# A change to a kernel

A Trainium2 kernel in Tile for eight cores. Each change is traced through the code before it is run; then its result is given, and at the end why.

## The inputs

From the reference program:

~~~python
D_MODEL = 1024
BATCH = 1
SEQ = 2048
DEPTH = 1
N_META = 16
SWA_HEADS = 8
SWA_KV_HEADS = 2
SWA_HEAD_DIM = 64
SWA_WIDTH = SWA_HEADS * SWA_HEAD_DIM
SWA_KV_WIDTH = SWA_KV_HEADS * SWA_HEAD_DIM
WINDOW = 128
GLA_HEADS = 4
GLA_WIDTH = D_MODEL - SWA_WIDTH
GLA_V_DIM = GLA_WIDTH // GLA_HEADS
GLA_K_DIM = GLA_V_DIM // 2
GLA_K_WIDTH = GLA_HEADS * GLA_K_DIM
GLA_GATE_RANK = 16
GLA_TAU = 16.0
GLA_CHUNK = 64
D_FF = ((8 * D_MODEL + 3 * 256 - 1) // (3 * 256)) * 256
LN_EPS = 1e-5
RMS_EPS = 1e-6
ALPHA = (2.0 * DEPTH) ** 0.25
BETA = (8.0 * DEPTH) ** -0.25
IN_SPLITS = (SWA_WIDTH, SWA_KV_WIDTH, SWA_KV_WIDTH,
             GLA_K_WIDTH, GLA_K_WIDTH, GLA_WIDTH,
             GLA_WIDTH, GLA_GATE_RANK)
D_IN = int(sum(IN_SPLITS))
NEG_INF = -1e30
kernel_name = "hymba_gla_swa_sink_alibi_deepnorm"
_drawn_inputs = setup_float32
def setup_float32(seed: int = 0) -> dict:
    key = jax.random.key(0)
    ks = jax.random.split(key, 20)
    f32 = jnp.float32
    nrm = lambda k, shape, s: jax.random.normal(k, shape, dtype=f32) * s
    col_scale = np.ones((D_IN,), dtype=np.float32)
    off = np.concatenate([[0], np.cumsum(IN_SPLITS)])
    col_scale[off[2]:off[3]] = BETA
    col_scale[off[5]:off[6]] = BETA
    return {
        "x": nrm(ks[0], (BATCH, SEQ, D_MODEL), 1.0),
        "meta_tokens": nrm(ks[1], (N_META, D_MODEL), 1.0),
        "ln_in_g": 1.0 + nrm(ks[2], (D_MODEL,), 0.02),
        "ln_in_b": nrm(ks[3], (D_MODEL,), 0.02),
        "w_in": nrm(ks[4], (DEPTH, D_MODEL, D_IN), D_MODEL ** -0.5) * jnp.asarray(col_scale),
        "b_in": nrm(ks[5], (DEPTH, D_IN), 0.02),
        "w_gate_lr2": nrm(ks[6], (DEPTH, GLA_GATE_RANK, GLA_K_WIDTH), GLA_GATE_RANK ** -0.5),
        "b_gate_lr2": nrm(ks[7], (DEPTH, GLA_K_WIDTH), 0.1),
        "attn_sinks": nrm(ks[8], (DEPTH, SWA_HEADS), 0.5),
        "gla_norm_g": 1.0 + nrm(ks[9], (DEPTH, GLA_V_DIM), 0.02),
        "w_out": nrm(ks[10], (DEPTH, D_MODEL, D_MODEL), BETA * D_MODEL ** -0.5),
        "ln1_g": 1.0 + nrm(ks[11], (DEPTH, D_MODEL), 0.02),
        "ln1_b": nrm(ks[12], (DEPTH, D_MODEL), 0.02),
        "w_ffn_gate": nrm(ks[13], (DEPTH, D_MODEL, D_FF), D_MODEL ** -0.5),
        "w_ffn_up": nrm(ks[14], (DEPTH, D_MODEL, D_FF), D_MODEL ** -0.5),
        "w_ffn_down": nrm(ks[15], (DEPTH, D_FF, D_MODEL), BETA * D_FF ** -0.5),
        "ln2_g": 1.0 + nrm(ks[16], (DEPTH, D_MODEL), 0.02),
        "ln2_b": nrm(ks[17], (DEPTH, D_MODEL), 0.02),
    }
def setup_float32(seed=0):
    import zlib
    import numpy as np
    out = dict(_drawn_inputs(seed))
    spreads = {}
    factors = {'meta_tokens': 3.889,
     'b_in': 4.463,
     'b_gate_lr2': 5.816,
     'attn_sinks': 8.0,
     'gla_norm_g': 8.0,
     'ln1_g': 2.723,
     'ln1_b': 2.767,
     'ln2_g': 2.86,
     'ln2_b': 2.874}
    for name, (base, spread) in spreads.items():
        noise = np.random.default_rng([zlib.crc32(name.encode()), seed]).standard_normal(out[name].shape)
        drawn = base * np.exp(spread * noise) if base else spread * noise
        out[name] = __import__('jax').numpy.asarray(drawn.astype(out[name].dtype))
    for name, factor in factors.items():
        out[name] = (out[name] * factor).astype(out[name].dtype)
    return out
def setup_inputs():
    return {k: jnp.asarray(v).astype(jnp.bfloat16) for k, v in setup_float32(0).items()}
~~~

## The kernel

This version passes the check below. Parts that the changes do not touch are left out, as marked.

~~~python
import numpy as np
import concourse.bass as bass
import concourse.tile as tile
from concourse import mybir
from concourse.libnrt import PhysicalAddress, get_dma_mask_from_physical, logical_to_physical_core_id
FP32 = mybir.dt.float32
BF16 = mybir.dt.bfloat16
AF = mybir.ActivationFunctionType
ALU = mybir.AluOpType
AX = mybir.AxisListType
ALPHA = 2.0 ** 0.25
LN_EPS = 1e-5
RMS_EPS = 1e-6
TAU = 16.0
# ... lines 15 to 17 left out
def kernel(tc, ins, outs):
# ... lines 19 to 21 left out
    b_in = ins["b_in"]
# ... lines 23 to 30 left out
    with ExitStack() as st:
        const = st.enter_context(tc.sbuf_pool(name="const", bufs=1))
# ... lines 33 to 39 left out
        h1T = const.tile([128, 8, 256], BF16, name="h1T")
        mix = st.enter_context(ExitStack())
        act = mix.enter_context(tc.sbuf_pool(name="act", bufs=1))
        wk = mix.enter_context(tc.sbuf_pool(name="wk", bufs=2))
        def mm_ps(name="mm"):
            return ps.tile([128, 512], FP32, name=name, tag="mm", bufs=6)
        def tp_ps(name="tp"):
            return ps.tile([128, 1024], BF16, name=name, tag="tp", bufs=2)
        ACTF = nc.scalar.activation
        man = ExitStack()
        man.enter_context(tc.manual_schedule(engines={ET.PE, ET.Activation, ET.DVE, ET.Pool}))
        every = act.tile([128, 8, 260], BF16, name="every")
        ccs = ExitStack()
        cc1 = ccs.enter_context(tc.collective(replica_groups=GROUPS, shared_outs=[every[:]], sems=1))
        warm = const.tile([128, 1], FP32, name="warm")
        nc.vector.memset(warm[:], 0.0)
        wz = const.tile([128, 512], BF16, name="wz")
        nc.vector.memset(wz[:], 0.0)
# ... lines 58 to 63 stand in the diff
        nc.vector.memset(neghalf[:], -0.5)
        vs = act.tile([128, 3, 2, 65], BF16, name="vs")
        nc.vector.memset(vs[:], 1.0)
        ad = [act.tile([128, 2, 2, 128], BF16, name=f"ad{hh}") for hh in range(2)]
        for hh in range(2):
            nc.vector.memset(ad[hh][64:128, :, :, 0:64], 0.0)
        sbd = act.tile([128, 2, 2, 128], BF16, name="sbd")
# ... lines 71 to 76 left out
        xm = act.tile([16, 1024], BF16, name="xm")
        xh = act.tile([128, 1024], BF16, name="xh")
# ... lines 79 to 82 left out
        nc.sync.dma_start(out=xh[:], in_=x[0, bass.ds(halo_off, 128), :])
        tab = const.tile([128, 16], FP32, name="tab")
        nc.sync.dma_start(out=tab[:], in_=table_d[bass.ds(pid, 1), :].to_broadcast([128, 16]))
        def rows(t, r0, n, src, eng=None):
            (eng or nc.scalar).dma_start(out=t[r0:r0 + n, :], in_=src.rearrange("(a p) -> a p", p=128))
        nc.scalar.dma_start(out=xm[:], in_=ins["meta_tokens"][:, :])
        rows(vra, 0, 8, ins["ln_in_g"][:])
# ... lines 90 to 95 stand in the diff
        def load_wi(a, b):
            nc.sync.dma_start(out=wi[:, :, a:b], in_=w_in_v[:, :, a:b])
# ... lines 98 to 110 stand in the diff
        nc.sync.dma_start(out=wo[:], in_=w_out.rearrange("(k p) c -> p k c", p=128))
        wgu = []
        wgu_src = [ins[nm][0].rearrange("(k p) f -> p k f", p=128) for nm in ("w_ffn_gate", "w_ffn_up")]
        def load_gu(c, t):
# ... lines 115 to 118 left out
        def gu_tile(name="wgu"):
            return wts.tile([128, 2, 8, 256], BF16, name=name, tag="wgu", bufs=4)
        for c in range(4):
            load_gu(c, gu_tile())
        g2 = const.tile([128, 1024], BF16, name="g2")
        b2 = const.tile([128, 1024], BF16, name="b2")
        nc.sync.dma_start(out=g2[:], in_=ins["ln2_g"][0:1, :].to_broadcast([128, 1024]))
        nc.sync.dma_start(out=b2[:], in_=ins["ln2_b"][0:1, :].to_broadcast([128, 1024]))
# ... lines 127 to 136 stand in the diff
        meta_o = (128, 0)
        for blk in range(2):
            p0, p1 = prev_c[blk]
            nc.gpsimd.iota(dist[:, blk, p0:p1], pattern=[[-1, 128]], base=128, channel_multiplier=1,
                           allow_small_or_imprecise_dtypes=True)
            nc.gpsimd.affine_select(out=dist[:, blk, p0:p1], in_=dist[:, blk, p0:p1], compare_op=ALU.is_gt,
                                    fill=1e30, base=0, pattern=[[1, 128]], channel_multiplier=-1)
# ... lines 144 to 146 left out
            nc.gpsimd.affine_select(out=dist[:, blk, c0:c1], in_=dist[:, blk, c0:c1], compare_op=ALU.is_ge,
                                    fill=1e30, base=0, pattern=[[-1, 128]], channel_multiplier=1)
# ... lines 149 to 152 left out
        bias = const.tile([128, 2, 8, 274], FP32, name="bias")
        def bias_mul(h, eng):
            if eng == 0:
                nc.vector.tensor_scalar(out=bias[:, :, h, :], in0=dist[:], scalar1=-(2.0 ** -(h + 1)), scalar2=None, op0=ALU.mult)
            else:
                nc.scalar.mul(out=bias[:, :, h, :], in_=dist[:], mul=-(2.0 ** -(h + 1)))
# ... lines 159 to 166 stand in the diff
        def pow_rs(rs, n=1):
            nc.gpsimd.tensor_tensor(out=rs, in0=rs, in1=neghalf[0:rs.shape[0], 0:n], op=ALU.pow)
        def ln_stats_dve(srcs, p, eps):
            stt = wk.tile([128, 2, 6], FP32, name="stt", tag="stt", bufs=4)
            for jj in range(2):
                nc.vector.bn_stats(out=stt[0:p, jj, :], in_=srcs[jj])
            mv = wk.tile([128, 2], FP32, name="mv", tag="mv", bufs=4)
            nc.vector.bn_aggr(out=mv[0:p, :], in_=stt[0:p].rearrange("p a b -> p (a b)"))
            rs = wk.tile([128, 1], FP32, name="rs", tag="rs", bufs=4)
            nc.vector.tensor_scalar(out=rs[0:p], in0=mv[0:p, 1:2], scalar1=eps, scalar2=None, op0=ALU.add)
            pow_rs(rs[0:p])
            return mv, rs
        pts = [act.tile([128, 274, 8], BF16, name=f"pt{b}") for b in range(2)]
        junk_v = pts[1][:].rearrange("p k h -> p (k h)")[:, 0:1024]
        def sums_act(src, p):
            mv = wk.tile([128, 2], FP32, name="mva", tag="mva", bufs=3)
            ACTF(out=junk_v[0:p], in_=src, func=AF.Identity, scale=1.0 / 1024, accum_out=mv[0:p, 0:1])
            ACTF(out=junk_v[0:p], in_=src, func=AF.Square, scale=1.0 / 32, accum_out=mv[0:p, 1:2])
            return mv
        def sums_fin(mv, p, eps):
            sq = wk.tile([128, 1], FP32, name="sq", tag="sq", bufs=3)
            nc.vector.tensor_tensor(out=sq[0:p], in0=mv[0:p, 0:1], in1=mv[0:p, 0:1], op=ALU.mult)
            rs = wk.tile([128, 1], FP32, name="rsa", tag="rsa", bufs=3)
            nc.vector.scalar_tensor_tensor(out=rs[0:p], in0=mv[0:p, 1:2], scalar=eps, in1=sq[0:p], op0=ALU.add, op1=ALU.subtract)
            pow_rs(rs[0:p])
            return rs
        def ln_apply(src, p, mv, rs):
            nc.vector.tensor_scalar(out=src, in0=src, scalar1=mv[0:p, 0:1], scalar2=rs[0:p, :],
                                    op0=ALU.subtract, op1=ALU.mult)
        def evac_affine(eng, out_ap, in_ap, g_ap, b_ap):
            if eng == 0:
                nc.vector.tensor_scalar(out=out_ap, in0=in_ap, scalar1=g_ap, scalar2=b_ap,
                                        op0=ALU.mult, op1=ALU.add)
            else:
                ACTF(out=out_ap, in_=in_ap, func=AF.Identity, bias=b_ap, scale=g_ap)
# ... lines 202 to 242 stand in the diff
            p = mm_ps()
            n = r1 - r0
            for k in KO:
                nc.tensor.matmul(p[0:m, 0:n], lhsT=wi[:, k, cols:cols + m], rhs=hT[:, k, r0:r1],
                                 start=(k == 0), stop=(k == 7))
# ... lines 248 to 257 stand in the diff
            if eng == 0:
                nc.vector.tensor_scalar(out=qT[:, t, :], in0=p[:, 0:256], scalar1=col(V_Q + t), scalar2=0.125,
                                        op0=ALU.add, op1=ALU.mult)
            else:
                ACTF(out=qT[:, t, :], in_=p[:, 0:256], func=AF.Identity, scale=0.125, bias=vce[:, t:t + 1])
        q_proj(0, 1)
        q_proj(1, 0)
        tpx = [tp_ps("tp_aux").rearrange("p (k c) -> p k c", k=4) for _ in range(2)]
        for k in range(8):
            nc.tensor.transpose(tpx[k // 4][:, k % 4, 128:144], xm[:, k * 128:(k + 1) * 128], ident[0:16, 0:16])
        for k in range(8):
            nc.tensor.transpose(tpx[k // 4][:, k % 4, 0:128], xh[:, k * 128:(k + 1) * 128], ident[:])
        for k in KO:
# ... lines 271 to 277 stand in the diff
        nc.gpsimd.tensor_scalar(out=nslp[:], in0=nsl[:], scalar1=tab[:, 0:1], scalar2=None, op0=ALU.mult)
        halo_m = const.tile([128, 1], FP32, name="halo_m")
        nc.gpsimd.tensor_scalar(out=halo_m[:], in0=tab[:, 1:2], scalar1=-1.0, scalar2=None, op0=ALU.mult)
        def bias_fix(h0, h1):
            nc.vector.tensor_scalar(out=bias[:, 0, h0:h1, 0:128], in0=bias[:, 0, h0:h1, 0:128],
                                    scalar1=halo_m[:], scalar2=None, op0=ALU.add)
            for blk in range(2):
                m0 = meta_o[blk]
# ... lines 286 to 291 stand in the diff
        p = projT(2304, 128, 402, m=16)
        glT = act.tile([16, 274], BF16, name="glT")
        nc.vector.tensor_scalar(out=glT[:], in0=p[0:16, 0:274], scalar1=col(V_GL, 0, 16), scalar2=None, op0=ALU.add)
        kT = act.tile([128, 2, 402], BF16, name="kT")
        p = projT(512, 0, 402)
# ... lines 297 to 301 left out
        cs = act.tile([128, 2, 274], FP32, name="cs")
        for ct in range(2):
# ... lines 304 to 318 left out
        b128 = act.tile([128, 2, 2], FP32, name="b128")
        for par in range(2):
# ... lines 321 to 323 left out
        dms = []
        for ct in range(2):
# ... lines 326 to 330 left out
            dm = wk.tile([128, 4, 64], FP32, name="dm", tag="dm")
            nc.gpsimd.tensor_tensor(out=dm[:], in0=bc, in1=rf[:].to_broadcast([128, 4, 64]), op=ALU.subtract)
            nc.gpsimd.tensor_scalar(out=dm[:], in0=dm[:], scalar1=85.0 * TAU, scalar2=-85.0 * TAU, op0=ALU.min, op1=ALU.max)
            d1 = wk.tile([128, 2, 2, 64], FP32, name="d1", tag="d1")
# ... lines 335 to 339 left out
        def score(blk, h):
            kc = (0, 128)[blk]
            jq, par, g = h // 2, h % 2, h // 4
# ... lines 343 to 350 left out
        def scores(blk, g):
            for h in range(4 * g, 4 * g + 4):
                score(blk, h)
        at = {}
        def at_m(blk):
            m0 = meta_o[blk]
            tpm = tp_ps("tpm")
            nc.tensor.transpose(tpm[:, 0:128], pts[blk][:, m0:m0 + 16, :].rearrange("p k h -> p (k h)"), ident[:])
            ptm = wk.tile([128, 128], BF16, name="ptm", tag="ptm")
            ACTF(out=ptm[:], in_=tpm[:, 0:128], func=AF.Copy)
            at[blk, "m"] = ptm
            at[blk, "o"] = wk.tile([128, 512], BF16, name="osb", tag="osb")
        def chunks(blk):
            return (((0, 128), 0), ((146, 274), 1)) if blk == 0 else (((18, 146), 1), ((146, 274), 2))
        def at_t(blk, g):
            P = pts[blk]
            tpa = tp_ps("tpa")
            for ci, ((c0, c1), _) in enumerate(chunks(blk)):
                for t in range(4):
                    nc.tensor.transpose(tpa[:, ci * 512 + t * 128:ci * 512 + (t + 1) * 128], P[:, c0:c1, g * 4 + t], ident[:])
            pta = wk.tile([128, 2, 512], BF16, name="pta", tag="pta", bufs=2)
            if g == 0:
                nc.vector.tensor_copy(out=pta[:].rearrange("p a b -> p (a b)"), in_=tpa[:])
            else:
                nc.scalar.copy(out=pta[:].rearrange("p a b -> p (a b)"), in_=tpa[:])
            at[blk, g] = pta
        def at_v(blk, g):
            pta, ptm, osb, P, m0 = at[blk, g], at[blk, "m"], at[blk, "o"], pts[blk], meta_o[blk]
            o_ps = mm_ps("o_ps")
            for t in range(4):
                for ci in range(2):
                    nc.tensor.matmul(o_ps[:, t * 65:(t + 1) * 65], lhsT=pta[:, ci, t * 128:(t + 1) * 128],
                                     rhs=vs[:, chunks(blk)[ci][1], g, :], start=(t == 0 and ci == 0), stop=False, skip_group_check=True)
            nc.tensor.matmul(o_ps[:, 0:260], lhsT=ptm[:], rhs=vbd[:, g * 4:(g + 1) * 4, :].rearrange("p h d -> p (h d)"),
                             start=False, stop=True, skip_group_check=True)
            ov = o_ps[:, 0:260].rearrange("p (t d) -> p t d", t=4)
            den = wk.tile([128, 4, 1], FP32, name="den", tag="den")
            nc.vector.tensor_tensor(out=den[:], in0=ov[:, :, 64:65], in1=P[:, m0 + 16, g * 4:(g + 1) * 4].unsqueeze(2), op=ALU.add)
            nc.vector.reciprocal(out=den[:], in_=den[:])
            nc.vector.tensor_tensor(out=osb[:, g * 256:(g + 1) * 256].rearrange("p (t d) -> p t d", t=4), in0=ov[:, :, 0:64],
                                    in1=den[:].to_broadcast([128, 4, 64]), op=ALU.mult)
        def at_o(blk):
            osb = at[blk, "o"]
            tpo = tp_ps("tpo")
            for t in range(4):
                nc.tensor.transpose(tpo[:, t * 128:(t + 1) * 128], osb[:, t * 128:(t + 1) * 128], ident[:])
            ACTF(out=oT[:, 0:4, blk * 128:(blk + 1) * 128], in_=tpo[:, 0:512].rearrange("p (t q) -> p t q", t=4),
                 func=AF.Copy, scale=1.0 / ALPHA)
# ... lines 399 to 401 left out
        for ct in range(2):
# ... lines 403 to 407 left out
        nc.gpsimd.tensor_tensor(out=snd[:, 258:260].unsqueeze(2), in0=btot[:, :, 0:1], in1=snd[:, 256:258].unsqueeze(2), op=ALU.subtract)
        scores(0, 0)
        kgT = act.tile([128, 2, 274], BF16, name="kgT")
        for ct in range(2):
            p = projT(1024 + ct * 128, 128, 402)
            if ct == 0:
# ... lines 414 to 419 stand in the diff
            nc.vector.tensor_tensor(out=ks[:, ct, 18:274], in0=kgT[:, ct, 18:274], in1=e[:, 18:274], op=ALU.mult)
        q_proj(2, 0)
# ... lines 422 to 429 stand in the diff
            nc.vector.tensor_tensor(out=vg[:, tt, :], in0=p[:], in1=bb[:, 128:640], op=ALU.add)
        kst = act.tile([128, 2, 256], BF16, name="kst")
        kstm = act.tile([16, 256], BF16, name="kstm")
        tp = tp_ps("tp_ks")
        for tt in range(2):
# ... lines 435 to 437 left out
        for ct in range(2):
            nc.tensor.transpose(tp[0:16, 512 + ct * 128:512 + (ct + 1) * 128], ks[:, ct, 0:16], ident[:])
        nc.vector.tensor_copy(out=kst[:].rearrange("p a b -> p (a b)"), in_=tp[:, 0:512])
        nc.scalar.copy(out=kstm[:], in_=tp[0:16, 512:768])
# ... lines 442 to 453 left out
        for ct in range(2):
# ... lines 455 to 461 left out
        inc1 = cc1.remote_dma_broadcast_einops(every[:], snd[:], remote_sem=cc1.sems[0], repeat="R p f -> S p R f")
        cc1.wait_inc(cc1.sems[0], inc1, acquire=[every[:]])
        ccs.close()
        vgm = act.tile([16, 512], BF16, name="vgm")
        tp = tp_ps("tp_vm")
        for jx in range(4):
            nc.tensor.transpose(tp[0:16, jx * 128:(jx + 1) * 128], vmT[:, jx, :], ident[:])
        nc.tensor.transpose(tp[:, 512:640], vrT[:].rearrange("p k h -> p (k h)"), ident[:])
        nc.scalar.copy(out=vgm[:], in_=tp[0:16, 0:512])
        nc.vector.tensor_tensor(out=vbd[:, :, 0:64].rearrange("p (g t) d -> p g t d", g=2),
# ... lines 472 to 550 stand in the diff
            pv = p[:].rearrange("p (tt ct i) -> p tt ct i", tt=2, ct=2)
            for tt in range(2):
                o = tt * 128
                for ct in range(2):
                    nc.tensor.matmul(pv[0:64, tt, ct, 0:64], lhsT=km[hs, ct, o:o + 64], rhs=qm[hs, ct, o:o + 64], start=True, stop=True)
                    nc.tensor.matmul(pv[64:128, tt, ct, 64:128], lhsT=km[hs, ct, o + 64:o + 128], rhs=qm[hs, ct, o + 64:o + 128], start=True, stop=True)
                    nc.tensor.matmul(pv[0:64, tt, ct, 64:128], lhsT=x1[hs, ct, o:o + 64], rhs=x1[hs, ct, o + 64:o + 128], start=True, stop=True)
# ... lines 558 to 566 stand in the diff
            for ct in range(2):
                nc.tensor.matmul(p[:, ct * 128:(ct + 1) * 128], lhsT=x2[hs, ct, 0:128], rhs=x2[hs, ct, 128:256], start=True, stop=True)
# ... lines 569 to 601 stand in the diff
            for half in range(2):
                for j in range(4):
                    nc.tensor.matmul(pp[half][:, j * 128:(j + 1) * 128], lhsT=hT[:, half * 4 + j, own(tt)],
                                     rhs=ident[:], start=(j == 0), stop=False, skip_group_check=True)
# ... lines 606 to 612 left out
        def og_mm(tt):
# ... lines 614 to 623 left out
            for ct in range(2):
                nc.tensor.matmul(o_ps[:, ct * 256:(ct + 1) * 256], lhsT=qi[:, ct, tt * 128:(tt + 1) * 128],
                                 rhs=sbd[:, ct].rearrange("p h d -> p (h d)"), start=False, stop=True, skip_group_check=True)
        def og_norm(tt):
            o_ps = ogs[tt]
            p0f = pts[0][:].rearrange("p k h -> p (k h)")
            sq = p0f[:, 1024:2048].bitcast(FP32).rearrange("p (h d) -> p h d", h=4)
            ACTF(out=sq.rearrange("p h d -> p (h d)"), in_=o_ps[:], func=AF.Square, scale=128.0 ** -0.5)
# ... lines 632 to 639 stand in the diff
                nc.vector.scalar_tensor_tensor(out=og[:, hs], in0=o_ps[:, hs], scalar=rs4[:, h:h + 1], in1=sr[:, tt, hs],
                                               op0=ALU.mult, op1=ALU.mult)
            ogs[tt] = og
        def og_t(tt):
            og = ogs[tt]
            tp = tp_ps("tp_og")
# ... lines 646 to 652 stand in the diff
            stt = wk.tile([128, 2, 6], FP32, name="stt", tag="stt", bufs=4)
            for jj in range(2):
                nc.vector.bn_stats(out=stt[:, jj, :], in_=pp[jj][:])
            mv = wk.tile([128, 2], FP32, name="mv", tag="mv", bufs=4)
# ... lines 657 to 664 stand in the diff
            nc.vector.tensor_scalar(out=xn[:, 0:512], in0=pp[0][:], scalar1=mv[:, 0:1], scalar2=rs[:],
                                    op0=ALU.subtract, op1=ALU.mult)
            ACTF(out=xn[:, 512:1024], in_=pp[1][:], func=AF.Identity, bias=nmr[:], scale=rs[:])
        def ln1_b(tt):
            xn = xo[:, tt, :]
            tps = [tp_ps("tp_h1") for _ in range(2)]
# ... lines 671 to 675 left out
        def gate_up(f, c0, c1):
# ... lines 677 to 679 left out
            pu = mm_ps("pu")
            for gi, p in enumerate((pg, pu)):
                for k in KO:
                    nc.tensor.matmul(p[:, 0:n], lhsT=t[:, gi, k, jf * 128:(jf + 1) * 128], rhs=h1T[:, k, c0:c1],
                                     start=(k == 0), stop=(k == 7))
            sg = sgp.tile([128, 256], BF16, name="sg", tag="sg", bufs=3)
# ... lines 686 to 709 stand in the diff
        for f in range(SPLIT):
            gate_up(f, 0, 128)
            if f == 0:
                ln1_a(1)
            if f == 2:
                ln1_b(1)
# ... lines 716 to 719 left out
        act = st.enter_context(tc.sbuf_pool(name="ffn", bufs=1, reuse_waits="tile"))
        wk = st.enter_context(tc.sbuf_pool(name="wkf", bufs=2, reuse_waits="tile"))
# ... lines 722 to 733 left out
        with tc.collective(replica_groups=GROUPS, shared_outs=[evs[:]], sems=3) as cc:
            piece = 0
            for tt in range(2):
# ... lines 737 to 755 left out
                rs = wk.tile([128, 1], FP32, name="rs", tag="rs")
# ... lines 757 to 760 left out
                for half in range(2):
                    hs = slice(half * 512, (half + 1) * 512)
# ... lines 763 to 773 left out
                    for arm in tc.SwitchCoreId([mybir.EngineType.Pool, mybir.EngineType.SP], n=256):
                        rank = arm.logical % 8
                        base = arm.logical - rank
# ... lines 777 to 790 left out
~~~

## The check

Each version is built for the chip and then run in the instruction-level simulator with its race detector on. The run must end, and the outputs must be finite and agree with the reference within bounds. A version can fail by a data race, a semaphore race, a deadlock, NaN or inf, wrong values, a read of memory that it has not written, or a refusal by the build. The simulator fills memory that was never written with NaN and refuses most reads of bytes that still belong to an earlier tile. Tile gives a tile its slot at its first write; tiles of one tag take their slots in the order in which the code first writes them, while other ready work may be reordered; a deadlock over slots is found when the kernel is built. The race detector takes semaphore waits and drains, with what follows from them, as order. Queue order serves between TensorE's matmuls and transposes, except in the row-tile case below; on another engine it does not order a compute instruction's write after an earlier compute instruction's read, whatever the distance. It also counts as data races, when nothing orders them, two engines on one PSUM bank and 32-partition quadrant, reads included; two matmuls from different row tiles of one tiling mode into one bank and quadrant; and two Pool instructions in which different Q7 cores both read or both write the same 16 partitions, the cores being counted from each operand's start partition. A wait on an engine's compute instruction covers its earlier compute instructions. Most reads of SBUF or PSUM bytes last written under another tensor's name are refused, padding included.

## Change 1, to the kernel above

~~~diff
--- before.py
+++ after.py
@@ -58,6 +58,7 @@
         vra = const.tile([34, 128], BF16, name="vra")
         vrb = const.tile([32, 128], BF16, name="vrb")
         nc.vector.memset(vrb[:], 0.0)
+        vrc = const.tile([17, 128], BF16, name="vrc")
         hT = act.tile([128, 8, 402], BF16, name="hT")
         nc.vector.memset(hT[:, :, 144:146], 0.0)
         neghalf = const.tile([128, 4], FP32, name="neghalf")
@@ -90,6 +91,16 @@
         rows(vra, 8, 8, ins["ln_in_b"][:])
         rows(vra, 16, 18, b_in[0, 0:2304])
         ACTF(out=warm[:], in_=warm[:], func=AF.Softplus)
+        ident = const.tile([128, 128], BF16, name="ident")
+        nc.gpsimd.memset(ident[:], 0.0)
+        nc.gpsimd.affine_select(out=ident[:], in_=ident[:], compare_op=ALU.not_equal, fill=1.0,
+                                base=0, pattern=[[-1, 128]], channel_multiplier=1)
+        wg2 = const.tile([16, 256], BF16, name="wg2")
+        sk = const.tile([128, 8], BF16, name="sk")
+        nc.gpsimd.dma_start(out=vrb[0:1, 0:16], in_=b_in[0:1, 2304:2320])
+        nc.gpsimd.dma_start(out=wg2[:], in_=ins["w_gate_lr2"][0])
+        rows(vrb, 1, 2, ins["b_gate_lr2"][0, :], nc.gpsimd)
+        nc.gpsimd.dma_start(out=sk[:], in_=ins["attn_sinks"][0:1, :].to_broadcast([128, 8]))
         w_in = ins["w_in"]
         wi = wts.tile([128, 8, 2320], BF16, name="wi", tag="wi")
         w_in_v = w_in[0].rearrange("(k p) e -> p k e", p=128)
@@ -98,13 +109,12 @@
         load_wi(0, 256)
         load_wi(2304, 2320)
         load_wi(512, 768)
-        load_wi(1024, 1280)
+        load_wi(768, 1280)
         bb = const.tile([128, 1152], BF16, name="bb")
         nc.sync.dma_start(out=bb[:, 0:128], in_=b_in[0:1, 640:768].to_broadcast([128, 128]))
         load_wi(256, 512)
         load_wi(1280, 1792)
         nc.sync.dma_start(out=bb[:, 128:1152], in_=b_in[0:1, 1280:2304].to_broadcast([128, 1024]))
-        load_wi(768, 1024)
         load_wi(1792, 2304)
         wo = wts.tile([128, 8, 1024], BF16, name="wo")
         w_out = ins["w_out"][0]
@@ -127,10 +137,6 @@
         wgm = wts.tile([128, 4, 2, 8, 256], BF16, name="wgm", tag="wi")
         for c in range(4):
             load_gu(4 + c, wgm[:, c])
-        ident = const.tile([128, 128], BF16, name="ident")
-        nc.gpsimd.memset(ident[:], 0.0)
-        nc.gpsimd.affine_select(out=ident[:], in_=ident[:], compare_op=ALU.not_equal, fill=1.0,
-                                base=0, pattern=[[-1, 128]], channel_multiplier=1)
         dist = const.tile([128, 2, 274], FP32, name="dist")
         prev_c = ((0, 128), (18, 146))
         cur_c = ((146, 274), (146, 274))
@@ -159,8 +165,10 @@
         wps = mm_ps("wps")
         for i in range(18):
             nc.tensor.matmul(wps[:], lhsT=wz[:, 0:128], rhs=wz[:], start=True, stop=True)
-        V_LG, V_LB, V_Q, V_K, V_VS, V_QG, V_KG, V_VG, V_1G, V_1B, V_BG, V_GN, V_GL = 0, 8, 16, 20, 21, 22, 24, 26, 34, 42, 50, 52, 53
+        V_LG, V_LB, V_Q, V_K, V_VS, V_QG, V_KG, V_VG, V_GL, V_BG, V_GN, V_1G, V_1B = 0, 8, 16, 20, 21, 22, 24, 26, 34, 35, 37, 38, 46
         vca = const.tile([128, 34], FP32, name="vca")
+        vce = const.tile([128, 6], FP32, name="vce")
+        vcg = const.tile([128, 2], FP32, name="vcg")
         vcb = const.tile([128, 20], FP32, name="vcb")
         def col(i, p0=0, p1=128, n=1):
             return vca[p0:p1, i:i + n] if i < 34 else vcb[p0:p1, i - 34:i - 34 + n]
@@ -202,41 +210,34 @@
         xs = [xo[:, t, :] for t in range(2)]
         mask8 = const.tile([128, 8], FP32, name="mask8")
         nc.vector.tensor_reduce(out=mask8[:], in_=ident[:].rearrange("p (k h) -> p h k", h=8), axis=AX.X, op=ALU.add)
-        mv_m = sums_act(xm[:], 16)
+        lnm = ln_stats_dve([xm[:, 0:512], xm[:, 512:1024]], 16, LN_EPS)
         bias_mul(3, 1)
         ln0 = ln_stats_dve([xs[0][:, 0:512], xs[0][:, 512:1024]], 128, LN_EPS)
         mv_1 = sums_act(xs[1], 128)
-        mv_h = sums_act(xh[:], 128)
         bias_mul(4, 1)
-        rs_m = sums_fin(mv_m, 16, LN_EPS)
-        bias_mul(0, 0)
-        rs_1 = sums_fin(mv_1, 128, LN_EPS)
-        ln_apply(xs[0], 128, *ln0)
+        ln_apply(xm[:], 16, *lnm)
         vca_ps = ps.tile([128, 1024], BF16, name="vca_ps", tag="mm", bufs=6)
         nc.tensor.transpose(vca_ps[:, 0:34], vra[:], ident[0:34, 0:34])
         nc.vector.tensor_copy(out=vca[:], in_=vca_ps[:, 0:34])
+        ln_apply(xs[0], 128, *ln0)
         tpo_ = [tp_ps("tp_own").rearrange("p (k c) -> p k c", k=4) for _ in range(2)]
         def tpose_own(t):
             for k in range(8):
                 nc.tensor.transpose(tpo_[k // 4][:, k % 4, t * 128:(t + 1) * 128], xs[t][:, k * 128:(k + 1) * 128], ident[:])
         tpose_own(0)
-        rs_h = sums_fin(mv_h, 128, LN_EPS)
+        rs_1 = sums_fin(mv_1, 128, LN_EPS)
+        lnh = ln_stats_dve([xh[:, 0:512], xh[:, 512:1024]], 128, LN_EPS)
         ln_apply(xs[1], 128, mv_1, rs_1)
         tpose_own(1)
-        ln_apply(xm[:], 16, mv_m, rs_m)
-        ln_apply(xh[:], 128, mv_h, rs_h)
+        rows(vrc, 0, 1, ins["gla_norm_g"][0, :], nc.gpsimd)
+        rows(vrc, 1, 8, ins["ln1_g"][0, :], nc.gpsimd)
+        rows(vrc, 9, 8, ins["ln1_b"][0, :], nc.gpsimd)
+        nc.vector.tensor_scalar(out=vce[:], in0=vca[:, 16:22], scalar1=0.125, scalar2=None, op0=ALU.mult)
+        nc.vector.tensor_scalar(out=vcg[:], in0=vca[:, V_QG:V_QG + 2], scalar1=0.125, scalar2=None, op0=ALU.mult)
         KO = (0, 4, 1, 5, 2, 6, 3, 7)
         for k in KO:
             evac_affine(k // 4, hT[:, k, 146:402], tpo_[k // 4][:, k % 4, :], col(V_LG + k), col(V_LB + k))
-        wg2 = const.tile([16, 256], BF16, name="wg2")
-        sk = const.tile([128, 8], BF16, name="sk")
-        nc.gpsimd.dma_start(out=vrb[19:20, 0:16], in_=b_in[0:1, 2304:2320])
-        nc.gpsimd.dma_start(out=wg2[:], in_=ins["w_gate_lr2"][0])
-        rows(vrb, 16, 2, ins["b_gate_lr2"][0, :], nc.gpsimd)
-        rows(vrb, 18, 1, ins["gla_norm_g"][0, :], nc.gpsimd)
-        rows(vrb, 0, 8, ins["ln1_g"][0, :], nc.gpsimd)
-        rows(vrb, 8, 8, ins["ln1_b"][0, :], nc.gpsimd)
-        nc.gpsimd.dma_start(out=sk[:], in_=ins["attn_sinks"][0:1, :].to_broadcast([128, 8]))
+        ln_apply(xh[:], 128, *lnh)
         bias_mul(1, 0)
         bias_mul(2, 0)
         def projT(cols, r0, r1, m=128):
@@ -248,10 +249,6 @@
             return p
         def own(tt):
             return slice(146 + tt * 128, 146 + (tt + 1) * 128)
-        vce = const.tile([128, 6], FP32, name="vce")
-        nc.vector.tensor_scalar(out=vce[:], in0=vca[:, 16:22], scalar1=0.125, scalar2=None, op0=ALU.mult)
-        vcg = const.tile([128, 2], FP32, name="vcg")
-        nc.vector.tensor_scalar(out=vcg[:], in0=vca[:, V_QG:V_QG + 2], scalar1=0.125, scalar2=None, op0=ALU.mult)
         qT = act.tile([128, 4, 256], BF16, name="qT")
         def q_proj(t, eng):
             p = projT(t * 128, 146, 402)
@@ -271,7 +268,7 @@
             evac_affine(k // 4, hT[:, k, 0:144], tpx[k // 4][:, k % 4, 0:144], col(V_LG + k), col(V_LB + k))
         vcb_ps = tp_ps("vcb_ps")
         nc.tensor.transpose(vcb_ps[:, 0:32], vrb[:], ident[0:32, 0:32])
-        nc.vector.tensor_copy(out=vcb[:], in_=vcb_ps[:, 0:20])
+        nc.vector.tensor_copy(out=vcb[:, 0:3], in_=vcb_ps[:, 0:3])
         nbg = act.tile([128, 2], FP32, name="nbg")
         nc.vector.tensor_scalar(out=nbg[:], in0=col(V_BG, n=2), scalar1=-1.0, scalar2=None, op0=ALU.mult)
         nslp = const.tile([128, 8], FP32, name="nslp")
@@ -286,6 +283,8 @@
                 nc.gpsimd.tensor_tensor(out=bias[:, blk, h0:h1, m0:m0 + 16], in0=bias[:, blk, h0:h1, m0:m0 + 16],
                                         in1=nslp[:, h0:h1].unsqueeze(2).to_broadcast([128, h1 - h0, 16]), op=ALU.add)
                 nc.gpsimd.tensor_copy(out=bias[:, blk, h0:h1, m0 + 16:m0 + 17], in_=sk[:, h0:h1].unsqueeze(2))
+        for h in range(3):
+            bias_mul(h, 0)
         bias_fix(0, 4)
         for h in (5, 6, 7):
             nc.gpsimd.tensor_scalar(out=bias[:, :, h, :], in0=dist[:], scalar1=-(2.0 ** -(h + 1)), scalar2=None, op0=ALU.mult)
@@ -414,6 +413,16 @@
                 ACTF(out=kgT[:, ct, :], in_=p[:, 0:274], func=AF.Identity, bias=col(V_KG + ct))
             else:
                 nc.vector.tensor_scalar(out=kgT[:, ct, :], in0=p[:, 0:274], scalar1=col(V_KG + ct), scalar2=None, op0=ALU.add)
+        qgT = act.tile([128, 2, 256], BF16, name="qgT")
+        def qg_proj(ct, eng):
+            p = projT(768 + ct * 128, 146, 402)
+            if eng == 0:
+                nc.vector.tensor_scalar(out=qgT[:, ct, :], in0=p[:, 0:256], scalar1=col(V_QG + ct), scalar2=0.125,
+                                        op0=ALU.add, op1=ALU.mult)
+            else:
+                ACTF(out=qgT[:, ct, :], in_=p[:, 0:256], func=AF.Identity, scale=0.125, bias=vcg[:, ct:ct + 1])
+        qg_proj(0, 1)
+        qg_proj(1, 0)
         for ct in range(2):
             e = es[ct]
             nc.vector.tensor_tensor(out=ks[:, ct, 0:16], in0=kgT[:, ct, 0:16], in1=e[:, 0:16], op=ALU.mult)
@@ -422,8 +431,48 @@
         q_proj(3, 1)
         bias_fix(4, 8)
         scores(0, 1)
+        qi = act.tile([128, 2, 256], BF16, name="qi")
+        qm = act.tile([128, 2, 256], BF16, name="qm")
+        km = act.tile([128, 2, 256], BF16, name="km")
+        x1 = act.tile([128, 2, 256], BF16, name="x1")
+        x2 = act.tile([128, 2, 256], BF16, name="x2")
+        def decays(ct):
+            b = cs[:, ct, 18:274]
+            kk = kgT[:, ct, 18:274]
+            dm, d1 = dms[ct]
+            dmf = dm[:].rearrange("p c t -> p (c t)")
+            e1 = wk.tile([128, 256], BF16, name="e1", tag="e1")
+            ACTF(out=e1[:], in_=dmf, func=AF.Exp, scale=-1.0 / TAU)
+            nc.vector.tensor_tensor(out=qm[:, ct, :], in0=qgT[:, ct, :], in1=e1[:], op=ALU.mult)
+            e2 = wk.tile([128, 256], BF16, name="e2", tag="e2")
+            ACTF(out=e2[:], in_=dmf, func=AF.Exp, scale=1.0 / TAU)
+            nc.vector.tensor_tensor(out=km[:, ct, :], in0=kk, in1=e2[:], op=ALU.mult)
+            e3 = wk.tile([128, 256], BF16, name="e3", tag="e3")
+            e3v = e3[:].rearrange("p (h c t) -> p h c t", h=2, c=2)
+            for par in range(2):
+                ACTF(out=e3v[:, :, par, :], in_=d1[:, :, par, :], func=AF.Exp, scale=(1 - 2 * par) / TAU)
+            for par, src in ((0, kk), (1, qgT[:, ct, :])):
+                v = lambda a: a.rearrange("p (h c t) -> p h c t", h=2, c=2)[:, :, par, :]
+                nc.vector.tensor_tensor(out=v(x1[:, ct, :]), in0=v(src), in1=v(e3[:]), op=ALU.mult)
+            e4 = wk.tile([128, 256], BF16, name="e4", tag="e4")
+            for par in range(2):
+                sl = slice(par * 128, (par + 1) * 128)
+                ACTF(out=e4[:, sl], in_=b[:, sl], func=AF.Exp, scale=(1 - 2 * par) / TAU, bias=b128[:, ct, par:par + 1])
+            nc.vector.tensor_tensor(out=x2[:, ct, 0:128], in0=kk[:, 0:128], in1=e4[:, 0:128], op=ALU.mult)
+            nc.vector.tensor_tensor(out=x2[:, ct, 128:256], in0=qgT[:, ct, 128:256], in1=e4[:, 128:256], op=ALU.mult)
+            e = wk.tile([128, 256], BF16, name="ei", tag="ei")
+            ACTF(out=e[:], in_=b, func=AF.Exp, scale=-1.0 / TAU)
+            nc.gpsimd.tensor_tensor(out=qi[:, ct, :], in0=qgT[:, ct, :], in1=e[:], op=ALU.mult)
+        vcc_ps = tp_ps("vcc_ps")
+        nc.tensor.transpose(vcc_ps[:, 0:17], vrc[:], ident[0:17, 0:17])
+        nc.vector.tensor_copy(out=vcb[:, 3:20], in_=vcc_ps[:, 0:17])
+        causal = const.tile([128, 128], FP32, name="causal")
+        nc.gpsimd.memset(causal[:], 1.0)
+        nc.gpsimd.affine_select(out=causal[:], in_=causal[:], compare_op=ALU.is_ge, fill=0.0,
+                                base=0, pattern=[[1, 128]], channel_multiplier=-1)
         vg = act.tile([128, 2, 512], BF16, name="vg")
         for tt in range(2):
+            decays(tt)
             p = mm_ps()
             for k in range(8):
                 nc.tensor.matmul(p[:], lhsT=hT[:, k, own(tt)], rhs=wi[:, k, 1280:1792], start=(k == 0), stop=(k == 7))
@@ -472,79 +521,23 @@
                                 in0=tp[:, 512:640].rearrange("p (g d) -> p g d", g=2).unsqueeze(2).to_broadcast([128, 2, 4, 64]),
                                 in1=mask8[:].rearrange("p (g t) -> p g t", g=2).unsqueeze(3).to_broadcast([128, 2, 4, 64]), op=ALU.mult)
         nc.gpsimd.tensor_copy(out=vbd[:, :, 64:65], in_=mask8[:].unsqueeze(2))
-        qgT = act.tile([128, 2, 256], BF16, name="qgT")
-        def qg_proj(ct, eng):
-            p = projT(768 + ct * 128, 146, 402)
-            if eng == 0:
-                nc.vector.tensor_scalar(out=qgT[:, ct, :], in0=p[:, 0:256], scalar1=col(V_QG + ct), scalar2=0.125,
-                                        op0=ALU.add, op1=ALU.mult)
-            else:
-                ACTF(out=qgT[:, ct, :], in_=p[:, 0:256], func=AF.Identity, scale=0.125, bias=vcg[:, ct:ct + 1])
         rg = act.tile([128, 2, 512], BF16, name="rg")
         def rg_proj(tt):
             p = mm_ps()
             for k in range(8):
                 nc.tensor.matmul(p[:], lhsT=hT[:, k, own(tt)], rhs=wi[:, k, 1792:2304], start=(k == 0), stop=(k == 7))
             nc.vector.tensor_tensor(out=rg[:, tt, :], in0=p[:], in1=bb[:, 640:1152], op=ALU.add)
-        at_m(0)
-        at_t(0, 0)
-        qg_proj(0, 1)
-        at_t(0, 1)
-        qg_proj(1, 0)
-        sm_ps = mm_ps("sm_ps")
-        for ct in range(2):
-            for hh in range(2):
-                h = 2 * ct + hh
-                nc.tensor.matmul(sm_ps[hh * 64:(hh + 1) * 64, ct * 128:(ct + 1) * 128],
-                                 lhsT=kstm[:, ct * 128 + hh * 64:ct * 128 + (hh + 1) * 64],
-                                 rhs=vgm[:, h * 128:(h + 1) * 128], start=True, stop=True)
+        a2 = []
         smeta = act.tile([128, 256], BF16, name="smeta")
-        nc.scalar.copy(out=smeta[:], in_=sm_ps[:, 0:256])
-        at_v(0, 0)
-        at_v(0, 1)
-        rg_proj(0)
-        qi = act.tile([128, 2, 256], BF16, name="qi")
-        qm = act.tile([128, 2, 256], BF16, name="qm")
-        km = act.tile([128, 2, 256], BF16, name="km")
-        x1 = act.tile([128, 2, 256], BF16, name="x1")
-        x2 = act.tile([128, 2, 256], BF16, name="x2")
-        def decays(ct):
-            b = cs[:, ct, 18:274]
-            kk = kgT[:, ct, 18:274]
-            dm, d1 = dms[ct]
-            dmf = dm[:].rearrange("p c t -> p (c t)")
-            e1 = wk.tile([128, 256], BF16, name="e1", tag="e1")
-            ACTF(out=e1[:], in_=dmf, func=AF.Exp, scale=-1.0 / TAU)
-            nc.vector.tensor_tensor(out=qm[:, ct, :], in0=qgT[:, ct, :], in1=e1[:], op=ALU.mult)
-            e2 = wk.tile([128, 256], BF16, name="e2", tag="e2")
-            ACTF(out=e2[:], in_=dmf, func=AF.Exp, scale=1.0 / TAU)
-            nc.vector.tensor_tensor(out=km[:, ct, :], in0=kk, in1=e2[:], op=ALU.mult)
-            e3 = wk.tile([128, 256], BF16, name="e3", tag="e3")
-            e3v = e3[:].rearrange("p (h c t) -> p h c t", h=2, c=2)
-            for par in range(2):
-                ACTF(out=e3v[:, :, par, :], in_=d1[:, :, par, :], func=AF.Exp, scale=(1 - 2 * par) / TAU)
-            for par, src in ((0, kk), (1, qgT[:, ct, :])):
-                v = lambda a: a.rearrange("p (h c t) -> p h c t", h=2, c=2)[:, :, par, :]
-                nc.vector.tensor_tensor(out=v(x1[:, ct, :]), in0=v(src), in1=v(e3[:]), op=ALU.mult)
-            e4 = wk.tile([128, 256], BF16, name="e4", tag="e4")
-            for par in range(2):
-                sl = slice(par * 128, (par + 1) * 128)
-                ACTF(out=e4[:, sl], in_=b[:, sl], func=AF.Exp, scale=(1 - 2 * par) / TAU, bias=b128[:, ct, par:par + 1])
-            nc.vector.tensor_tensor(out=x2[:, ct, 0:128], in0=kk[:, 0:128], in1=e4[:, 0:128], op=ALU.mult)
-            nc.vector.tensor_tensor(out=x2[:, ct, 128:256], in0=qgT[:, ct, 128:256], in1=e4[:, 128:256], op=ALU.mult)
-            e = wk.tile([128, 256], BF16, name="ei", tag="ei")
-            ACTF(out=e[:], in_=b, func=AF.Exp, scale=-1.0 / TAU)
-            nc.gpsimd.tensor_tensor(out=qi[:, ct, :], in0=qgT[:, ct, :], in1=e[:], op=ALU.mult)
-        causal = const.tile([128, 128], FP32, name="causal")
-        nc.gpsimd.memset(causal[:], 1.0)
-        nc.gpsimd.affine_select(out=causal[:], in_=causal[:], compare_op=ALU.is_ge, fill=0.0,
-                                base=0, pattern=[[1, 128]], channel_multiplier=-1)
-        decays(0)
-        at_o(0)
-        decays(1)
-        scores(1, 0)
-        rg_proj(1)
-        a2 = []
+        def smeta_f():
+            sm_ps = mm_ps("sm_ps")
+            for ct in range(2):
+                for hh in range(2):
+                    h = 2 * ct + hh
+                    nc.tensor.matmul(sm_ps[hh * 64:(hh + 1) * 64, ct * 128:(ct + 1) * 128],
+                                     lhsT=kstm[:, ct * 128 + hh * 64:ct * 128 + (hh + 1) * 64],
+                                     rhs=vgm[:, h * 128:(h + 1) * 128], start=True, stop=True)
+            nc.scalar.copy(out=smeta[:], in_=sm_ps[:, 0:256])
         def intra(hh):
             hs = slice(hh * 64, (hh + 1) * 64)
             p = mm_ps()
@@ -558,9 +551,15 @@
             a = ad[hh]
             pf = p[:].rearrange("p (s i) -> p s i", s=4)
             af = a[:].rearrange("p tt ct i -> p (tt ct) i")
-            nc.vector.tensor_tensor(out=af[0:64], in0=pf[0:64], in1=causal[0:64, :].unsqueeze(1).to_broadcast([64, 4, 128]), op=ALU.mult)
-            nc.vector.tensor_tensor(out=af[64:128, :, 64:128], in0=pf[64:128, :, 64:128],
-                                    in1=causal[64:128, 64:128].unsqueeze(1).to_broadcast([64, 4, 64]), op=ALU.mult)
+            if hh == 0:
+                nc.vector.tensor_tensor(out=af[0:64], in0=pf[0:64], in1=causal[0:64, :].unsqueeze(1).to_broadcast([64, 4, 128]), op=ALU.mult)
+                nc.vector.tensor_tensor(out=af[64:128, :, 64:128], in0=pf[64:128, :, 64:128],
+                                        in1=causal[64:128, 64:128].unsqueeze(1).to_broadcast([64, 4, 64]), op=ALU.mult)
+            else:
+                nc.scalar.copy(out=af[0:64], in_=pf[0:64])
+                nc.scalar.copy(out=af[64:128, :, 64:128], in_=pf[64:128, :, 64:128])
+                nc.gpsimd.affine_select(out=af, in_=af, compare_op=ALU.is_ge, fill=0.0, base=0,
+                                        pattern=[[0, 4], [1, 128]], channel_multiplier=-1)
         def cross(hh):
             hs = slice(hh * 64, (hh + 1) * 64)
             p = mm_ps()
@@ -569,33 +568,42 @@
             a = act.tile([128, 2, 128], BF16, name=f"a2{hh}")
             nc.scalar.copy(out=a[:].rearrange("p c i -> p (c i)"), in_=p[:, 0:256])
             a2.append(a)
-        for hh in range(2):
-            intra(hh)
-        for hh in range(2):
-            cross(hh)
         bm = act.tile([128, 2, 8], FP32, name="bm")
         wgt = act.tile([128, 2, 9], FP32, name="wgt")
-        pcs = []
-        for ct in range(2):
-            nc.vector.tensor_tensor(out=bm[:, ct, :], in0=every[:, :, 256 + ct], in1=every[:, :, 258 + ct], op=ALU.add)
-            nc.vector.tensor_tensor(out=bm[:, ct, :], in0=bm[:, ct, :], in1=tab[:, 2:10], op=ALU.mult)
-            pc = wk.tile([128, 8], FP32, name="pc", tag="pc")
-            nc.vector.tensor_tensor_scan(out=pc[:], data0=bm[:, ct, :], data1=bm[:, ct, :], initial=0.0, op0=ALU.add, op1=ALU.bypass)
-            ACTF(out=wgt[:, ct, 0:8], in_=pc[:], func=AF.Exp, scale=-1.0, bias=pc[:, 7:8])
-            ACTF(out=wgt[:, ct, 8:9], in_=pc[:, 7:8], func=AF.Exp)
-        for ct in range(2):
-            nc.vector.tensor_tensor(out=wgt[:, ct, 0:8], in0=wgt[:, ct, 0:8], in1=tab[:, 2:10], op=ALU.mult)
-        si_ps = mm_ps("si_ps")
-        dgs = {}
-        for ct in range(2):
-            for r in (0, 1, 2, 3, 4, 5, 6, 8):
-                dg = wk.tile([128, 128], BF16, name="dg", tag="dg", bufs=6)
-                nc.vector.tensor_scalar(out=dg[:], in0=ident[:], scalar1=wgt[:, ct, r:r + 1], scalar2=None, op0=ALU.mult)
-                src = every[:, r, ct * 128:(ct + 1) * 128] if r < 8 else smeta[:, ct * 128:(ct + 1) * 128]
-                nc.tensor.matmul(si_ps[:, ct * 128:(ct + 1) * 128], lhsT=dg[:], rhs=src, start=(r == 0), stop=(r == 8))
-        for hh in range(2):
-            hs = slice(hh * 64, (hh + 1) * 64)
-            nc.vector.tensor_copy(out=sbd[hs, :, hh, :], in_=si_ps[hs, 0:256].rearrange("p (c d) -> p c d", c=2))
+        def prefix():
+            for ct in range(2):
+                nc.vector.tensor_tensor(out=bm[:, ct, :], in0=every[:, :, 256 + ct], in1=every[:, :, 258 + ct], op=ALU.add)
+            nc.vector.tensor_tensor(out=bm[:], in0=bm[:], in1=tab[:, 2:10].unsqueeze(1).to_broadcast([128, 2, 8]), op=ALU.mult)
+            pcs = []
+            for ct in range(2):
+                pc = wk.tile([128, 8], FP32, name="pc", tag="pc")
+                nc.vector.tensor_tensor_scan(out=pc[:], data0=bm[:, ct, :], data1=bm[:, ct, :], initial=0.0, op0=ALU.add, op1=ALU.bypass)
+                ACTF(out=wgt[:, ct, 0:8], in_=pc[:], func=AF.Exp, scale=-1.0, bias=pc[:, 7:8])
+                ACTF(out=wgt[:, ct, 8:9], in_=pc[:, 7:8], func=AF.Exp)
+            for ct in range(2):
+                nc.vector.tensor_tensor(out=wgt[:, ct, 0:8], in0=wgt[:, ct, 0:8], in1=tab[:, 2:10], op=ALU.mult)
+            si_ps = mm_ps("si_ps")
+            dgs = {}
+            RR = (0, 1, 2, 3, 4, 5, 6, 8)
+            for r in RR:
+                for ct in range(2):
+                    dg = dgs[ct, r] = wk.tile([128, 128], BF16, name="dg", tag="dg", bufs=6)
+                    if ct == 0:
+                        nc.vector.tensor_scalar(out=dg[:], in0=ident[:], scalar1=wgt[:, ct, r:r + 1], scalar2=None, op0=ALU.mult)
+                    else:
+                        ACTF(out=dg[:], in_=ident[:], func=AF.Copy, scale=wgt[:, ct, r:r + 1])
+                    src = every[:, r, ct * 128:(ct + 1) * 128] if r < 8 else smeta[:, ct * 128:(ct + 1) * 128]
+                    nc.tensor.matmul(si_ps[:, ct * 128:(ct + 1) * 128], lhsT=dg[:], rhs=src,
+                                     start=(r == 0 and ct == 0), stop=(r == 8), skip_group_check=True)
+            for hh in range(2):
+                hs = slice(hh * 64, (hh + 1) * 64)
+                nc.vector.tensor_copy(out=sbd[hs, :, hh, :], in_=si_ps[hs, 0:256].rearrange("p (c d) -> p c d", c=2))
+        sr = act.tile([128, 2, 512], BF16, name="sr")
+        th = h1T[:, 0:4, :].rearrange("p (t a) c -> p t (a c)", t=2)
+        def silu_r(tt):
+            ACTF(out=th[:, tt, :], in_=rg[:, tt, :], func=AF.Tanh, scale=0.5)
+            nc.gpsimd.tensor_tensor(out=th[:, tt, :], in0=th[:, tt, :], in1=rg[:, tt, :], op=ALU.mult)
+            nc.gpsimd.tensor_tensor(out=sr[:, tt, :], in0=th[:, tt, :], in1=rg[:, tt, :], op=ALU.add)
         ops = {}
         def op_a(tt):
             pp = ops[tt] = [mm_ps("op") for _ in range(2)]
@@ -632,8 +640,7 @@
             rs4 = wk.tile([128, 4], FP32, name="rs4", tag="rs4")
             nc.vector.tensor_reduce(out=rs4[:], in_=sq, axis=AX.X, op=ALU.add)
             nc.vector.tensor_scalar(out=rs4[:], in0=rs4[:], scalar1=RMS_EPS, scalar2=None, op0=ALU.add)
-            ACTF(out=rs4[:], in_=rs4[:], func=AF.Sqrt)
-            nc.vector.reciprocal(out=rs4[:], in_=rs4[:])
+            pow_rs(rs4[:], 4)
             og = p0f[:, tt * 512:(tt + 1) * 512]
             for h in range(4):
                 hs = slice(h * 128, (h + 1) * 128)
@@ -646,7 +653,7 @@
             for h in range(4):
                 nc.tensor.transpose(tp[:, h * 128:(h + 1) * 128], og[:, h * 128:(h + 1) * 128], ident[:])
             nc.vector.tensor_scalar(out=oT[:, 4:8, tt * 128:(tt + 1) * 128], in0=tp[:, 0:512].rearrange("p (h q) -> p h q", h=4),
-                                    scalar1=col(V_GN), scalar2=1.0 / ALPHA, op0=ALU.mult, op1=ALU.mult)
+                                    scalar1=col(V_GN), scalar2=0.5 / ALPHA, op0=ALU.mult, op1=ALU.mult)
         xns = {}
         def ln1_a(tt):
             pp = ops[tt]
@@ -657,8 +664,7 @@
             nc.vector.bn_aggr(out=mv[:], in_=stt[:].rearrange("p a b -> p (a b)"))
             rs = wk.tile([128, 1], FP32, name="rs", tag="rs", bufs=4)
             nc.vector.tensor_scalar(out=rs[:], in0=mv[:, 1:2], scalar1=LN_EPS / ALPHA ** 2, scalar2=None, op0=ALU.add)
-            ACTF(out=rs[:], in_=rs[:], func=AF.Sqrt)
-            nc.vector.reciprocal(out=rs[:], in_=rs[:])
+            pow_rs(rs[:])
             xn = xo[:, tt, :]
             nmr = wk.tile([128, 1], FP32, name="nmr", tag="nmr")
             nc.vector.scalar_tensor_tensor(out=nmr[:], in0=mv[:, 0:1], scalar=-1.0, in1=rs[:], op0=ALU.mult, op1=ALU.mult)
@@ -686,24 +692,39 @@
             ACTF(out=sg[:, 0:n], in_=pg[:, 0:n], func=AF.Silu)
             nc.vector.scalar_tensor_tensor(out=aTs[f][:, c0:c1], in0=pu[:, 0:n], scalar=1.0 / ALPHA, in1=sg[:, 0:n],
                                            op0=ALU.mult, op1=ALU.mult)
+        for hh in range(2):
+            intra(hh)
+        for hh in range(2):
+            cross(hh)
+        at_m(0)
+        at_t(0, 0)
+        rg_proj(0)
+        at_t(0, 1)
+        smeta_f()
+        scores(1, 0)
+        at_v(0, 0)
+        at_v(0, 1)
+        silu_r(0)
+        rg_proj(1)
+        at_o(0)
         scores(1, 1)
-        sr = act.tile([128, 2, 512], BF16, name="sr")
-        ACTF(out=sr[:].rearrange("p a b -> p (a b)"), in_=rg[:].rearrange("p a b -> p (a b)"), func=AF.Silu)
+        prefix()
+        silu_r(1)
         og_mm(0)
+        og_norm(0)
         og_mm(1)
         op_a(0)
-        og_norm(0)
         at_m(1)
         at_t(1, 0)
+        at_t(1, 1)
         og_t(0)
-        at_t(1, 1)
+        og_norm(1)
         op_k(0, range(4, 8))
         at_v(1, 0)
+        at_v(1, 1)
         ln1_a(0)
-        at_v(1, 1)
-        og_norm(1)
+        og_t(1)
         at_o(1)
-        og_t(1)
         op_a(1)
         ln1_b(0)
         op_k(1, range(4, 8))
~~~

### Trace

1. The diff, hunk by hunk.
 - Hunk 1: new tile `vrc` [17,128] bf16, 256 bytes per partition.
 - Hunk 2: `ident` moves up; `wg2`, `sk` and Pool-queue loads into `vrb` rows 0 and 1:3 move up.
 - Hunk 3: `load_wi(768, 1280)` replaces two loads of `wi`.
 - Hunk 4: the old `ident` goes.
 - Hunk 5: new column numbers; `vce`, `vcg` allocated earlier.
 - Hunk 6: `xm` and `xh` statistics by `ln_stats_dve` (tags `stt`, `mv`, `rs`, 4 slots each); `vrc` loads; `bias_mul(0,0)` removed; `vce`/`vcg` computed earlier.
 - Hunks 7 and 8: old `vce`/`vcg` go; only `vcb[:, 0:3]` is copied.
 - Hunk 9: `bias_mul(h, 0)` for h = 0..2 before `bias_fix(0, 4)`.
 - Hunks 10 and 11: `qgT`, `decays`, `causal` move up; `vcc_ps` (tag `tp`) is new.
 - Hunk 12: `smeta_f` replaces inline code.
 - Hunk 13: `intra(1)` masks with ScalarE copies and a Pool select.
 - Hunk 14: `prefix` interleaves two groups in `si_ps`; `silu_r` uses `h1T` as scratch.
 - Hunks 15 to 17: `pow_rs` replaces Sqrt and reciprocal; the factor becomes `0.5 / ALPHA`.
 - Hunk 18: a new call order.

2. Do the new column numbers match the rows? `vrb` row 0 holds `b_in` 2304:2320 and rows 1:3 hold `b_gate_lr2`. `V_GL` = 34 is `vcb` column 0; `V_BG` = 35 is columns 1:3. Both are covered by `vcb[:, 0:3]`.
 `vrc` row 0 is `gla_norm_g`, rows 1:9 `ln1_g`, rows 9:17 `ln1_b`, all 17 rows full. The copy `vcb[:, 3:20]` places them at 3, 4..11 and 12..19. `V_GN` = 37 gives 3, `V_1G` = 38 gives 4, `V_1B` = 46 gives 12. All agree.

3. Are partly unwritten bytes read? `vrb` is memset whole before its DMAs, so its 32-row transpose reads only written bytes. The 17-column transpose has an odd bf16 count. The Trainium skill (PSUM page) says such a transpose zeroes the half-word after the last element; here that is column 17 of `vcc_ps`, and only 0:17 is read. The innermost run starts at offset 0, so the pairs are aligned and the elements land in place. `ident[0:17, 0:17]` matches 17 contraction rows.
 `V_GN` and the ln1 columns are used in `og_t` and `ln1_b`, later than the copy. Closed.

4. `ident` is written by Pool before `mask8`, the first printed reader. `vce` and `vcg` read `vca[:, 16:24]`, copied whole from `vca_ps` just before. `sums_act` now runs once, so `mva` uses one of three slots. `stt`, `mv` and `rs` take m, 0, h, then `ln1_a(0)` as the fourth. `ln1_a(1)` is the fifth and needs the slot of `lnm`, whose last reader is `ln_apply(xm[:], 16, *lnm)`, far earlier.
 `pow_rs(rs[0:16])` uses `neghalf[0:16, 0:1]`; `pow_rs(rs4[:], 4)` uses all four columns of `neghalf` [128,4], memset whole.

5. Is `bias` for heads 0..2 right? Heads 1 and 2 are written twice with the same product, and head 0 once. All three writes precede `bias_fix(0, 4)`, and nothing printed adds to these heads in between. A second multiply after the fix would have erased it; this one comes before. Head 3 is still written on ScalarE by `bias_mul(3, 1)`.

6. Does the wi load cover its readers? 768:1280 equals the removed 768:1024 plus the old 1024:1280. `qg_proj` reads 768:1024 and the key projection 1024:1280.
 `qg_proj` runs after the `kgT` loop, with `vcg` ready. `decays(0)` needs `cs`, `kgT`, `qgT`, `dms`, `b128`, all written above. The e1..ei tags have two slots for two calls.

7. `intra(1)`: does the Pool select give the same mask? The test is i − p >= 0 with pattern `[[0, 4], [1, 128]]`. Partition 0: every i kept. Partition 63: i from 63. Partition 64, i = 0..63: filled with 0, where `ad` was already memset. Partition 127: only 127. That is `causal`.
 The ScalarE copies read `pf[0:64]` over all 128 columns (filled by the first and third matmuls) and `pf[64:128, :, 64:128]` (the second). The unwritten PSUM block is not read. Pool touches only `ad`, which is SBUF, so the rule against Pool on PSUM holds. Could the unmasked half become inf? For that half the passing line multiplies by 0 in fp32, so an inf there would already have given NaN. bf16 keeps the exponent range.

8. `prefix`: two groups are open in one bank. `start=(r == 0 and ct == 0)` fires only on the first matmul, over all four quadrants. The skill's PSUM page says this clears the bits of the whole 2 KiB bank. Trip r=0, ct=1 writes columns 128:256 without the flag; the bits are clear, so it overwrites. Trip r=1, ct=0 adds in 0:128; r=8, ct=1 is the last and adds. With `start` on both ct values, the second would have cleared the first group's bits; the code avoids that.
 `dg` has six slots for 16 tiles. The seventh, (r=3, ct=0), waits for the matmul of (0,0), which depends only on earlier work; the r=8 matmuls read `smeta`, written by `smeta_f` before. No cycle. The ScalarE scale `wgt[:, ct, r:r + 1]` is a fp32 [128,1] operand, which ScalarE takes as a per-partition pointer.

9. `silu_r`: tanh(r/2)·r + r = 2·silu(r). `og` is linear in `sr`, and the norm uses `o_ps` only, so `0.5 / ALPHA` restores the factor. `th` views `h1T[:, 0:4, :]` as [128,2,512], 4·256 = 2·512 elements. `ln1_b(0)` is called after `silu_r(1)` and overwrites `h1T` under the same tile name, so Tile orders the write after Pool's reads. The bf16 cancellation for negative r leaves about 0.01 absolute, small beside typical gates.

10. Scratch in `pts[0]`: `og_norm(0)` writes `p0f[:, 1024:2048]`, and `at_v(0, g)` reads element 144·8 = 1152 onward for `den`. Both `at_v(0, ·)` calls come before `og_norm(0)`, and the overlap is on one tile, so a wait is generated. `og` 0 takes 0:512 and `og` 1 takes 512:1024; the shared `sq` is reduced before `og_norm(1)` writes it.

11. PSUM slots under the new order. Tag `mm` has six. `og_mm(0)` is freed by `og_norm(0)`; then `og_mm(1)` holds one and `op_a(0)` two, three in all. `og_norm(1)` frees one before `at_v(1, 0)` and `at_v(1, 1)`, which free theirs. `ln1_a(0)` frees two before `op_a(1)`. The peak stays below six.
 Tag `tp` has two, and each user is evacuated before the second next one in program order. `pta` has two slots: `at_t(1, 0)` needs `at_v(0, 0)` and `at_t(1, 1)` needs `at_v(0, 1)`, both earlier. No waiting cycle.

12. `every` is first read in `prefix`, after `wait_inc(..., acquire=[every[:]])`. The collective's lines are unchanged. `op_a(0)` follows `at_o(0)`, `op_a(1)` follows `at_o(1)`, and `op_k(tt, range(4, 8))` follows `og_t(tt)`. `a2` is filled by `cross` before `og_mm`. The added 256 bytes of `vrc` are small, and the total cannot be formed.

13. Weighing. Each suspicion closed. The riskiest new access is the second group in `si_ps`, closed by `start=(r == 0 and ct == 0)`; next are the `h1T` scratch and the odd 17-column transpose. What remains is a possible builder objection to the odd transpose or the pointer scale with Copy, neither supported by the code. The forecast is a pass.

Verdict before the run: it passes the check (chance of passing: 83 in 100).

### Result

The version passed the check.

## Why change 1 passed

A near version read memory that it had not written, or went out of bounds:

~~~text
concourse.bass_interp.WorkerFailure: Worker process crashed during simulation: 1 (exit code 1), 2 (exit code 1), 3 (exit code 1), 4 (exit code 1), 5 (exit code 1), 6 (exit code 1), 7 (exit code 1), 8 (exit code 1)
Worker 1 raised RuntimeError: Attempt to read data for sbuf tensor bias_234 (id: 39) accessed memory that's partially uninitialized
(The other workers' errors are in this exception's `raised`, and on stderr.)
~~~

From that version to this one:

~~~diff
--- before.py
+++ after.py
@@ -284,4 +284,6 @@
                                         in1=nslp[:, h0:h1].unsqueeze(2).to_broadcast([128, h1 - h0, 16]), op=ALU.add)
                 nc.gpsimd.tensor_copy(out=bias[:, blk, h0:h1, m0 + 16:m0 + 17], in_=sk[:, h0:h1].unsqueeze(2))
+        for h in range(3):
+            bias_mul(h, 0)
         bias_fix(0, 4)
         for h in (5, 6, 7):
~~~

The place that could most easily break is head 0 of `bias`. The change removes the early `bias_mul(0, 0)` and leaves `bias_mul(1, 0)`, `bias_mul(2, 0)`, `bias_mul(3, 1)` and `bias_mul(4, 1)`. `bias_fix(0, 4)` then reads `bias[:, 0, h0:h1, 0:128]` for heads 0 to 3, and on Pool the 16 meta columns of both blocks.

What fills head 0 now is `for h in range(3): bias_mul(h, 0)`, placed directly before `bias_fix(0, 4)`. The near version lacks exactly those two lines. There heads 1 to 3 had a writer and head 0 had none, so the read was "partially uninitialized" in tensor `bias_234`. The message names the tensor but not the instruction.

The rule that decides the case is the check's: a version can fail by a read of memory that it has not written. In the passing kernel before the change, the early `bias_mul(0, 0)` protected head 0.

For heads 1 and 2 the loop only repeats the same product from `dist`. It comes before the fix, so no correction is overwritten. On a chip the missing write would leave head 0 with stale bytes; that is not run.

The trace in hindsight. Step 5 decided it: it notes head 0 written "once", heads 1 and 2 twice, and all three writes before `bias_fix(0, 4)`. The near version's message confirms that this single write is needed. 

Step 9 rests on left-out lines for `ln1_b` overwriting `h1T`, and its "about 0.01 absolute" is an estimate that no run isolates. Step 12 rests on left-out lines for how `op_a` and `og_mm` use `oT` and `a2`.

The pass settles for the build and simulator the doubts left in step 13: the 17-column transpose and the per-partition scale with `AF.Copy`. It settles neither on a chip.

To carry over. When a change moves or removes one of several per-head initialising calls, list the writer of every head in the range that the next in-place update reads, and check that each write comes before that update.
